# A change to a kernel

A Trainium2 kernel in raw Bass. Each change is traced through the code before it is run; then its result is given, and at the end why.

## The inputs

From the reference program:

~~~python
D_MODEL = 1024
BATCH = 1
SEQ = 512
DEPTH = 2
N_MIXERS = 2
N_CONV_LAYERS = (DEPTH + 1) // 2
N_ATTN_LAYERS = DEPTH // 2
CONV_WIDTH = 3
N_HEADS = 16
HEAD_DIM = D_MODEL // N_HEADS
GRID_W = 64
WIN_H_MAX = 8
WIN_W = 16
D_FF = 4 * D_MODEL
NORM_EPS = 1e-6
kernel_name = "hybrid_shortconv_natten2d_encoder"
_drawn_inputs = setup_inputs
def setup_inputs(seed: int = 0) -> dict:
    key = jax.random.key(seed)
    ks = jax.random.split(key, 16)
    d = D_MODEL
    f32 = jnp.float32
    nrm = lambda k, shp, s: jax.random.normal(k, shp, f32) * s
    return {
        "x": nrm(ks[0], (BATCH, SEQ, d), 1.0),
        "norm_mix": 1.0 + nrm(ks[1], (DEPTH, d), 0.05),
        "conv_w_in": nrm(ks[2], (N_CONV_LAYERS, d, 3 * d), d ** -0.5),
        "conv_w": nrm(ks[3], (N_CONV_LAYERS, CONV_WIDTH, d), CONV_WIDTH ** -0.5),
        "conv_w_out": nrm(ks[4], (N_CONV_LAYERS, d, d), d ** -0.5),
        "attn_w_qkv": nrm(ks[5], (N_ATTN_LAYERS, d, 3 * d), d ** -0.5),
        "attn_rpb": nrm(ks[6], (N_ATTN_LAYERS, N_HEADS, 2 * WIN_H_MAX - 1, 2 * WIN_W - 1), 0.5),
        "attn_w_o": nrm(ks[7], (N_ATTN_LAYERS, d, d), d ** -0.5),
        "norm_mlp": 1.0 + nrm(ks[8], (DEPTH, d), 0.05),
        "mlp_w_up": nrm(ks[9], (DEPTH, d, D_FF), d ** -0.5),
        "mlp_w_down": nrm(ks[10], (DEPTH, D_FF, d), D_FF ** -0.5),
        "norm_final": 1.0 + nrm(ks[11], (d,), 0.05),
    }
def setup_inputs(seed=0):
    import zlib
    import numpy as np
    out = dict(_drawn_inputs(seed))
    spreads = {}
    factors = {}
    for name, (base, spread) in spreads.items():
        noise = np.random.default_rng([zlib.crc32(name.encode()), seed]).standard_normal(out[name].shape)
        drawn = base * np.exp(spread * noise) if base else spread * noise
        out[name] = __import__('jax').numpy.asarray(drawn.astype(out[name].dtype))
    for name, factor in factors.items():
        out[name] = (out[name] * factor).astype(out[name].dtype)
    return out
~~~

## The kernel

This version passes the check below. Parts that the changes do not touch are left out, as marked.

~~~python
import concourse.bass as bass
from concourse import mybir
from contextlib import ExitStack
P = 128
D = 1024
SEQ = 512
KT = D // P
HEADS = 16
HD = D // HEADS
ROWS, GW, WIN = 8, 64, 16
CHUNKS = 4
EPS = 1e-6
MLP_UNITS = 22 + 28 * (CHUNKS - 1)
W_CV = 0
W_B = 16
# ... lines 16 to 22 stand in the diff
SLOTS = 4
X_SLOTS = 4
NORMAL = ("P1", "P2", "P6", "P5", "P7", "P3", "P4")
# ... lines 26 to 33 stand in the diff
STARTS = (0, 1, CHUNKS + 1)
BY_UNIT = (0, 1, CHUNKS + 1)
FIRST_BANK = {"P1": 0, "P6": 0, "P7": 0, "P4": 0, "P5": 2, "P3": 2, "P2": 4}
UP_BANK = {"P1": 6, "P6": 6, "P7": 6, "P4": 6, "P5": 2, "P3": 2, "P2": 0}
X_SLOT_OF = {"P1": 0, "P2": 1, "P6": 2, "P5": 3}
# ... lines 39 to 50 left out
MATRIX = [(W_OUT, LAST, False)]
# ... lines 52 to 58 left out
Y_ROLES = ("Y11", "Y12", "Y21", "Y22")
# ... lines 60 to 66 left out
        elif s in (1, SEQ_ATTN):
# ... lines 68 to 81 left out
KEYS = [(0, 24), (8, 31), (24, 31), (40, 24)]
HALVES = [(0, 1), (3, 2)]
# ... lines 84 to 89 left out
def up_unit(n, m):
    return mlp_first(n, 0) + m
# ... lines 92 to 98 stand in the diff
        return W_OUT + 8 + w - W_V
# ... lines 100 to 105 stand in the diff
def by_block(tc):
    return [t for t in range(N_SECOND) if t not in BY_UNIT].index(tc)
# ... lines 108 to 113 left out
def adds_after(tc, name):
    order = order_of(tc)
# ... lines 116 to 118 left out
def first_bank(tc, name):
    return 2 if name == "P4" and tc in ENDS else FIRST_BANK[name]
def x_index(tc, pos):
# ... lines 122 to 128 stand in the diff
    with ctx:
        def sb(name, shape, dt=f32):
            return ctx.enter_context(nc.sbuf_tensor(name, shape, dt))
        def sem(name):
            return ctx.enter_context(nc.semaphore(name))
        xs = sb("xs", [P, 4, D])
        a_h = sb("a_h", [P, KT, SEQ], f32r)
        a_l = sb("a_l", [P, KT, SEQ], f32r)
# ... lines 137 to 139 left out
        wh_all = sb("w_h", [P, SLOTS, D], f32r)
        wl_all = sb("w_l", [P, SLOTS, D], f32r)
        hx = sb("hx", [P, 8 * D], f32r)
        big = sb("big", [P, 18 * D])
# ... lines 144 to 157 left out
        def second_form(t, w):
            return t[:, w % SLOTS, :].rearrange("p (k n) -> p k n", k=2)
        hraw = big[:, 0:4096].rearrange("p (k t) -> p k t", k=KT)
        S1 = big[:, 4096:5120].rearrange("p (k t) -> p k t", k=4)
        S2 = big[:, 5120:6144].rearrange("p (k t) -> p k t", k=4)
# ... lines 163 to 165 left out
        def block4(ap):
            return ap.rearrange("p (k t) -> p k t", k=4)
# ... lines 168 to 188 left out
        v_tile = [big[:, 6144 + D * t:6144 + D * (t + 1)] for t in range(4)]
# ... lines 190 to 197 left out
        h_h = hx[:, 0:4096].rearrange("p (k t) -> p k t", k=KT)
        h_l = hx[:, 4096:8192].rearrange("p (k t) -> p k t", k=KT)
        h_raw = big[:, 8192:10240].rearrange("p (k t) -> p k t", k=4)
# ... lines 201 to 206 stand in the diff
        def wo_part(name, low):
            if name in ("P5", "P6", "P3"):
                return s_part({"P5": "S1", "P6": "S2", "P3": "S4"}[name], low)
            k, t = {"P1": (0, 256), "P7": (0, 0), "P4": (4, 0), "P2": (4, 256)}[name]
# ... lines 211 to 218 left out
        banks = ctx.enter_context(nc.psum_tensor("bank", [P, 4096], f32))
        bank = [banks[:, 512 * b:512 * b + 512] for b in range(8)]
        def up_pair(name):
            return block4(banks[:, 512 * UP_BANK[name]:512 * UP_BANK[name] + 1024])
        score, tposed, attn_out = [bank[2:4], [bank[1], bank[7]]], bank[4:6], bank[6]
        attn_last = bank[7]
        sums, spread = bank[7][:, 0:4], bank[6]
        def norm_banks(n, half):
# ... lines 227 to 237 stand in the diff
            first, width = (0 if n == 0 else ROWS * KEYS[HALVES[half][0]][1]), ROWS * KEYS[HALVES[half][n]][1]
            return slice(first, first + width)
        def prob_at(half, par_, n):
            at = score_at(half, n)
            offset = par_ * PROB_W // 2
# ... lines 243 to 249 stand in the diff
        xs_in = sem("xs_in")
        par_in = sem("par_in")
        gb_in = sem("gb_in")
        y_first = {role: sem(f"{role}_first") for role in Y_ROLES}
        y_in = {role: sem(f"{role}_in") for role in Y_ROLES}
# ... lines 255 to 272 left out
        w_split = sem("w_split")
        unit_done = sem("unit_done")
        tile_done = sem("tile_done")
        taken = sem("taken")
        chain = sem("chain")
# ... lines 278 to 285 left out
        a_hi = sem("a_hi")
        a_ready = sem("a_ready")
# ... lines 288 to 309 left out
        out_ready = sem("out_ready")
        out_act = sem("out_act")
# ... lines 312 to 319 stand in the diff
        neg_ready = sem("neg_ready")
        exp_done = sem("exp_done")
# ... lines 322 to 332 left out
        s3_hi = sem("s3_hi")
        s3_lo = sem("s3_lo")
# ... lines 335 to 345 stand in the diff
        def tap(n, m):
            return par[:, (5 + n) * KT + m:(5 + n) * KT + m + 1]
        def loaded(q, role):
            return (y_in[role], 16 * q) if q else (y_first[role], 16)
        def source(w):
# ... lines 351 to 356 left out
            role, there, count = {"P1": ("Y11", *loaded(q, "Y11")), "P2": ("Y21", *loaded(q, "Y21")),
# ... lines 358 to 361 left out
        def a_place(n, half):
            return KT + 2 * KT * (n - 1) + KT * half
# ... lines 364 to 367 left out
        def block_count(tc, name):
            order = order_of(tc)
# ... lines 370 to 375 left out
        def _(sp):
            sp.dma_start(par[:], small).then_inc(par_in, 16)
            for k in range(KT):
# ... lines 379 to 396 stand in the diff
                        for t in range(4):
                            sp.dma_start(xs[:, t, :], x_tok[t]).then_inc(xs_in, 16)
            def load_matrix(q, roles=LOAD_ORDER):
                before = {at: role for role, at in ROOMS[q - 1].items()}
                for role in roles:
                    was = before[ROOMS[q][role]]
                    if q == SEQ_ATTN:
                        sp.wait_ge(pv_done, 2 * KT)
                        sp.wait_ge(s_lo["S4"], 2)
                    elif was != "free":
                        sp.wait_ge(w_split, part_end(q - 1, LAST_USE[was]))
# ... lines 408 to 439 left out
        def _(pool):
# ... lines 441 to 466 left out
            for role in LOAD_ORDER:
                pool.dma_start(room[ROOMS[0][role]], blocks[0, Y_ROLES.index(role)]).then_inc(y_first[role], 16)
            pool.dma_start(gb[:], gains).then_inc(gb_in, 16)
            pool.wait_ge(rows_in, 16 * ROWS)
            pool.wait_ge(masked_out, 16 * KT)
            for c in range(WIN):
                for blk in (0, 1, 3):
                    col = WIN * blk + c
                    start = min(max(col - WIN // 2, 0), GW - WIN)
                    at, first = start - KEYS[blk][0], start - col + WIN - 1
# ... lines 477 to 504 stand in the diff
                        pool.dma_start(v_shift[s - 1][HD:P, f], v_tile[s][0:HD, f]).then_inc(v_in, 16)
                    pool.dma_start(v_shift[s][0:HD, f], v_tile[s][HD:P, f]).then_inc(v_in, 16)
# ... lines 507 to 526 left out
        def _(pe):
            def three(dst, sh, sl, mh, ml, start, stop, again=False):
                nc.tensor.matmul(dst, sh, mh, start=start, stop=False, skip_group_check=again)
                nc.tensor.matmul(dst, sh, ml, start=False, stop=False, skip_group_check=again)
                return nc.tensor.matmul(dst, sl, mh, start=False, stop=stop, skip_group_check=again)
            def unit(w, b, half=None, ready=None, ks=range(KT)):
                wh, wl = first_form(wh_all, w), first_form(wl_all, w)
                cols = slice(0, SEQ) if half is None else slice(256 * half, 256 * half + 256)
                pe.wait_ge(w_split, w + 1)
                for k in ks:
                    if ready is not None:
                        pe.wait_ge(a_ready, ready + max(k + 1, 2))
                    last = three(bank[b][:, cols], wh[:, k, :], wl[:, k, :], a_h[:, k, cols], a_l[:, k, cols],
                                 k == 0, k == KT - 1, half is not None)
                if half != 0 and KT - 1 in ks:
                    last.then_inc(unit_done, 1)
# ... lines 543 to 551 left out
            def second(tc):
                order = order_of(tc)
                for pos, name in enumerate(order):
# ... lines 555 to 578 left out
                    xh, xl = x_part(tc, pos, False), x_part(tc, pos, True)
                    def step(k, t):
                        wh, wl = second_form(wh_all, w + k // 2), second_form(wl_all, w + k // 2)
# ... lines 582 to 607 left out
            def up_seven(n, c):
                q = 7 * n + 2 * c
                tb = 3 * n + c - 1
                first, order, _ = MATRIX[q]
                for pos, name in enumerate(order):
# ... lines 613 to 631 left out
                    dst = up_pair(name)
                    for u in range(2):
                        w = first + 2 * pos + u
                        wh, wl = second_form(wh_all, w), second_form(wl_all, w)
# ... lines 636 to 643 left out
            def mlp(n):
# ... lines 645 to 651 left out
                for m in range(4, KT):
                    pe.wait_ge(relu_done, 8 * n + m - 1)
                    unit(up_unit(n, m), up_bank(n, m))
                second(1 + CHUNKS * n)
# ... lines 656 to 676 stand in the diff
                    keys = slice(ROWS * c0, ROWS * (c0 + nk))
                    for q, k in ((q_h, k_h), (q_h, k_l), (q_l, k_h)):
# ... lines 679 to 683 left out
            def prob_transposes(half, j):
                if j == 0:
                    pe.wait_ge(banks_zero, 2)
# ... lines 687 to 697 left out
            def values(half, j):
# ... lines 699 to 707 left out
                for n, b in enumerate(HALVES[half]):
                    for c in range(2):
                        for par_ in range(2):
# ... lines 711 to 713 left out
                            dst = attn_last if j == KT - 1 and half else attn_out
# ... lines 715 to 717 left out
            def o_step(name, k, t):
                w = wo_unit(name) + k // 2
                wh, wl = second_form(wh_all, w), second_form(wl_all, w)
                xh, xl = wo_part(name, False), wo_part(name, True)
# ... lines 722 to 765 left out
            for w in range(5, W_OUT):
                if w < 20:
                    pe.wait_ge(taken, w - 3)
                else:
                    pe.wait_ge(h_ready, w - 19)
# ... lines 771 to 791 stand in the diff
                unit(W_QK + 2 * j + 2, q_bank(j + 1), ks=range(0 if j else 2, KT))
                prob_transposes(0, j)
                pe.wait_ge(s_free, 2 * j + 2)
                unit(W_QK + 2 * j + 3, k_bank(j + 1))
# ... lines 796 to 840 left out
        def _(act):
            def hi(w):
                if w >= W_END:
                    return
                src, there, count = source(w)
                act.wait_ge(there, count)
                act.wait_ge(unit_done, w - 3)
                nc.scalar.activation(wh_all[:, w % SLOTS, :], src, ACT.Copy).then_inc(w_hi, 1)
# ... lines 849 to 885 left out
            def a_round(n, half):
                at = slice(256 * half, 256 * half + 256)
                for k in range(KT):
                    act.wait_ge(tr_done, 8 * (n - 1) + 4 * half + k // 2 + 1)
                    src = bank[norm_banks(n, half)[k // 2]][:, 256 * (k % 2):256 * (k % 2) + 256]
                    nc.scalar.activation(a_h[:, k, at], src, ACT.Copy, scale=gain(n, k)).then_inc(a_hi, 1)
            def x_block(tc, name):
                pos = pos_of(tc, name)
                if name in ("P5", "P6", "P7", "P3"):
                    act.wait_ge(sb_ready, 4 * by_block(tc) + {"P5": 1, "P7": 2, "P6": 3, "P3": 4}[name])
                else:
                    act.wait_ge(xb_ready, 4 * by_block(tc) + {"P4": 1, "P1": 2, "P2": 4}[name])
                if name != "P4" and pos >= 3:
                    act.wait_ge(unit_done, product_end(tc, pos - 3))
# ... lines 900 to 906 stand in the diff
                act.wait_ge(c_relu, 4 * tb + i + 1)
                nc.scalar.activation(dst, dst, ACT.Square).then_inc(xb_ready, 1)
            def up_seven(n, c):
                tb, tc = 3 * n + c - 1, 1 + CHUNKS * n + c
                first = MATRIX[7 * n + 2 * c][0]
                for pos in range(7):
# ... lines 913 to 916 left out
                    act.wait_ge(unit_done, first + 2 * pos + 2)
# ... lines 918 to 925 left out
                    elif pos == 3:
                        nc.scalar.activation(X_BLOCK["X11"], up_pair("P5"), ACT.Copy).then_inc(up_copy, 1)
# ... lines 928 to 933 left out
                    elif pos == 5:
                        act.wait_ge(c_sum, 3 * tb + 3)
                        relu_square(tb, 2, X_BLOCK["X21"], X_BLOCK["X21"])
                    else:
# ... lines 938 to 945 stand in the diff
                for pos in range(7 if n is None else 5):
                    for u in range(2):
                        hi(first + 2 * pos + u + 4)
# ... lines 949 to 955 stand in the diff
                        if pos < 2:
                            x_rest(tc, pos + 4)
                        if pos == pos_of(tc, "P6"):
# ... lines 959 to 964 left out
                act.wait_ge(adds, adds_after(tc, "P3"))
# ... lines 966 to 982 left out
                for t in range(2):
                    act.wait_ge(adds, adds_after(tc, "P7") + t + 1)
                    squares(n, 2 + t, 0)
                    if n == 4:
                        last_root(t)
                        if t == 0:
                            act.wait_ge(xg_ready, 4)
                            nc.scalar.activation(xn[0], xg[0], ACT.Copy, scale=nrm[:, 5, 0:1]).then_inc(out_act, 1)
# ... lines 991 to 995 left out
                    return
# ... lines 997 to 1002 stand in the diff
                for m in range(KT):
                    w = up_unit(n, m)
                    act.wait_ge(unit_done, w + 1)
                    nc.scalar.activation(hraw[:, m, :], bank[up_bank(n, m)][:], ACT.Relu).then_inc(relu_done, 1)
                    hi(w + 4)
                    act.wait_ge(relu_done, 8 * n + m + 1)
                    nc.scalar.activation(hraw[:, m, :], hraw[:, m, :], ACT.Square).then_inc(h_ready, 1)
# ... lines 1010 to 1015 stand in the diff
                for c in range(1, CHUNKS):
                    up_seven(n, c)
                    second(tc + c)
            act.dma_start(raw_all[:, 0:4 * P], wave[0]).then_inc(first_in[0], 16)
# ... lines 1020 to 1022 left out
            nc.scalar.activation(wave_h[:, :, 0, :], stage(0), ACT.Copy).then_inc(piece_hi, 1)
            act.wait_ge(par_in, 16)
            for k in range(KT):
                act.wait_ge(x_in[k], 16)
                nc.scalar.activation(a_h[:, k, :], xT[:, k, :], ACT.Copy, scale=gain(0, k)).then_inc(a_hi, 1)
# ... lines 1028 to 1033 left out
            nc.scalar.activation(wh_all[:, 0, 0:512], raw_all[:, 0:512], ACT.Copy).then_inc(half_hi, 1)
            act.wait_ge(var_ready, 1)
            nc.scalar.activation(tok[:, 1, :], tok[:, 0, :], ACT.Sqrt).then_inc(std_ready, 1)
            act.wait_ge(unit_done, 1)
            nc.scalar.activation(wh_all[:, 0, 512:1024], raw_all[:, 512:1024], ACT.Copy).then_inc(w_hi, 1)
            for w in range(5, W_B + 4):
                hi(w)
            for m in range(KT):
                hi(W_B + m + 4)
# ... lines 1043 to 1073 stand in the diff
                    for par_ in range(2):
                        for n in range(2):
# ... lines 1076 to 1080 left out
                def evacuate(half):
                    act.wait_ge(t_done, 2 * j + (half + 1))
                    nc.scalar.activation(probT[half][:, 0:512], tposed[0][:], ACT.Copy).then_inc(pt_ready, 1)
# ... lines 1084 to 1151 left out
        def _(dve):
            steps = [0]
            def link(instruction):
                steps[0] = steps[0] + 1
                instruction.then_inc(chain, 1)
                dve.wait_ge(chain, steps[0])
            def lo(w):
                if w >= W_END:
                    return
                s = w % SLOTS
                src, _, _ = source(w)
                dve.wait_ge(w_hi, w + 1)
                nc.vector.tensor_tensor(wl_all[:, s, :], src, wh_all[:, s, :].bitcast(f32), ALU.subtract).then_inc(w_split, 1)
# ... lines 1165 to 1168 left out
            def x_first(tc, m):
                count = m + 1 if m < 5 else 3 * m - 9
                rest(tc, m // 4, slice(m % 4, m % 4 + 1), hraw[:, m:m + 1, 0:256], count)
            def x_sums(tc, k):
                count = 7 + 3 * k if k < 3 else 15
# ... lines 1174 to 1198 left out
                    nc.vector.tensor_tensor(room[at["Y12"]], room[at["Y12"]], room[at["Y11"]], ALU.subtract).then_inc(t_sum, 1)
# ... lines 1200 to 1204 left out
                    nc.vector.tensor_tensor(room[at["T2"]], room[at["Y12"]], room[at["Y22"]], ALU.subtract).then_inc(t_sum, 1)
# ... lines 1206 to 1215 left out
                    link(nc.vector.tensor_tensor(t0, t0, u_part("P1", False).bitcast(f32), ALU.subtract))
                elif i == 2:
                    nc.vector.tensor_tensor(t0, t0, u_part("P1", True).bitcast(f32), ALU.subtract).then_inc(in_sum, 1)
# ... lines 1219 to 1232 left out
            def c_add(tb, i):
                dst, name, copied = (("X22", "P2", 1), ("X11", "P7", 3), ("X21", "P3", 2))[i]
# ... lines 1235 to 1255 left out
            def up_seven(n, c):
                q, tb, tc = 7 * n + 2 * c, 3 * n + c - 1, 1 + CHUNKS * n + c
                first = MATRIX[q][0]
# ... lines 1259 to 1288 left out
            def evict(tc, pos):
# ... lines 1290 to 1295 left out
                if tc not in ENDS:
# ... lines 1297 to 1299 left out
                    dst = xs[:, 2 * half:2 * half + 2, 512 * f:512 * f + 512]
# ... lines 1301 to 1348 left out
            def second(tc):
                first, n = second_first(tc), {0: 1, CHUNKS: 2, 2 * CHUNKS: 4}.get(tc)
                order = order_of(tc)
# ... lines 1352 to 1407 left out
                dve.wait_ge(unit_done, first + 14)
                add(at + 1, 3, 0, 3)
                lo(first + 16)
                variance(n, 1)
# ... lines 1412 to 1417 stand in the diff
                for m in range(KT):
                    w = up_unit(n, m)
                    dve.wait_ge(unit_done, w + 1)
# ... lines 1421 to 1509 left out
            for m in range(KT):
                w = W_B + m
                dve.wait_ge(unit_done, w + 1)
                nc.vector.tensor_tensor(hraw[:, m, :], bank[w % 4][:], hraw[:, m, :], ALU.mult).then_inc(h_ready, 1)
# ... lines 1514 to 1520 left out
                if m > 4:
                    x_sums(0, m - 5)
# ... lines 1523 to 1535 stand in the diff
                dve.wait_ge(bias_in[j % 2], 16 * (j // 2 + 1))
                nc.vector.memset(stat[:, half, 2, :], 0.0)
                for par_ in range(2):
                    for n, b in enumerate(HALVES[half]):
                        q = 2 * par_ + n
                        last = nc.vector.tensor_tensor_reduce(
                            out=prob[half][:, prob_at(half, par_, n)], in0=score[half][par_][:, score_at(half, n)],
                            in1=head_bias[j % 2][:, par_, BIAS_AT[b]:BIAS_AT[b] + ROWS * KEYS[b][1]],
                            scale=1.0, scalar=-3e38, op0=ALU.add, op1=ALU.max,
# ... lines 1545 to 1560 left out
            def evacuate(half, j):
                dve.wait_ge(t_done, 2 * j + (half + 1))
                nc.vector.tensor_copy(probT[half][:, 512:1024], tposed[1][:]).then_inc(pt_ready_o, 1)
            def take_q(j):
                dve.wait_ge(qk_hi, 2 * j + 1)
                nc.vector.scalar_tensor_tensor(out=q_l, in0=bank[q_bank(j)][:], scalar=HD ** -0.5, in1=q_h.bitcast(f32),
                                               op0=ALU.mult, op1=ALU.subtract).then_inc(taken, 1)
# ... lines 1568 to 1577 stand in the diff
                                        ALU.subtract).then_inc(hh_lo, 1)
            def s1_sum(k):
                link(nc.vector.tensor_tensor(s_raw["S1"][:, k, :], attn_out[:, 0:256], s_raw["S1"][:, k, :], ALU.add))
            def s2_sum(k):
                return nc.vector.tensor_tensor(s_raw["S2"][:, k, :], s_raw["S2"][:, k, :], s_raw["S1"][:, k, :], ALU.subtract)
# ... lines 1583 to 1585 left out
                nc.vector.tensor_tensor(s_raw["S4"][:, k, :], src[:, 256:512], s_raw["S2"][:, k, :],
                                        ALU.add).then_inc(attn_free, 1)
# ... lines 1588 to 1595 left out
            def input_sums(j):
                if j < 4:
                    dve.wait_ge(raw_h, j + 1)
                    nc.vector.tensor_tensor(s3_room[:, j, :], h_raw[:, j, 0:256], h_raw[:, j, 256:512],
                                            ALU.subtract).then_inc(s3_ready, 1)
                    dve.wait_ge(hh_hi, j + 1)
                    nc.vector.tensor_tensor(h_l[:, j, 256:512], h_raw[:, j, 256:512], h_h[:, j, 256:512].bitcast(f32),
                                            ALU.subtract).then_inc(hh_lo, 1)
                else:
                    h_rest(j, slice(0, 512))
                    s1_sum(j - 4)
                    link(s2_sum(j - 4))
                    s4_sum(j - 4)
            for j in range(KT - 1):
# ... lines 1610 to 1615 stand in the diff
                    input_sums(j - 1)
                normalise(1, j)
                take_q(j + 1)
                lo(W_QK + 2 * j + 6)
# ... lines 1620 to 1694 left out
def kernel(x, norm_mix, conv_w_in, conv_w, conv_w_out, attn_w_qkv, attn_rpb, attn_w_o, norm_mlp,
# ... lines 1696 to 1702 left out
    def wide(w, rows, cols):
        block = w[2 * P * rows:2 * P * (rows + 1), 512 * cols:512 * (cols + 1)]
        return block.reshape(2, P, 512).transpose(1, 0, 2).reshape(P, 1024)
    def quarters(w):
        return [np.concatenate([wide(w, 2 * a, b), wide(w, 2 * a + 1, b)], axis=1) for a in range(2) for b in range(2)]
    w_in, w_qkv = conv_w_in[0], attn_w_qkv[0]
    order = []
    for m in range(KT):
        order += [units(w_in, 0, KT + m), units(w_in, 0, 2 * KT + m)]
# ... lines 1712 to 1738 stand in the diff
    args = [nc.dram_tensor(name, a.shape, mybir.dt.from_np(a.dtype), kind="ExternalInput").ap()
            for name, a in arrays.items()]
    out = nc.dram_tensor("out", (4, P, D), mybir.dt.float32, kind="ExternalOutput").ap()
    encoder(nc, *args, out)
    got = run_bass_kernel_spmd(nc, [arrays], core_ids=[0]).results[0]["out"]
    return np.ascontiguousarray(got.reshape(GW, ROWS, D).transpose(1, 0, 2).reshape(1, SEQ, D))
~~~

## The check

Each version is built for the chip and then run in the instruction-level simulator with its race detector on. The run must end, and the outputs must be finite and agree with the reference within bounds. A version can fail by a data race, a semaphore race, a deadlock, NaN or inf, wrong values, a read of memory that it has not written, or a refusal by the build. The simulator fills memory that was never written with NaN and refuses most reads of bytes that still belong to an earlier tile.

## Change 1, to the kernel above

~~~diff
--- before.py
+++ after.py
@@ -16,7 +16,7 @@
 W_OUT = 24
 W_MLP0 = 38
 W_V = W_MLP0 + MLP_UNITS
-W_QK = W_V + 8
+W_QK = W_V + 14
 W_WO = W_QK + 16
 W_MLP1 = W_WO + 14
 W_END = W_MLP1 + MLP_UNITS
@@ -26,8 +26,10 @@
 LAST = ("P1", "P2", "P5", "P6", "P3", "P7", "P4")
 INNER = ("P1", "P5", "P6", "P2", "P7", "P3", "P4")
 INNER_LAST = ("P1", "P5", "P6", "P2", "P3", "P7", "P4")
+V_UNIT = {"P1": 0, "P2": 2, "P4": 6, "P5": 8, "P6": 10, "P7": 12, "P3": 14}
+V_BANK = {"P1": 4, "P6": 4, "P7": 4, "P2": 6, "P5": 6, "P3": 6, "P4": 0}
 WO_ORDER = ("P1", "P7", "P4", "P6", "P5", "P2", "P3")
-WO_PART = {"P1": "Y11", "P7": "T3", "P4": "T4", "P6": "T2", "P5": "T1", "P2": "Y21", "P3": "Y22"}
+PART = {"P1": "Y11", "P7": "T3", "P4": "T4", "P6": "T2", "P5": "T1", "P2": "Y21", "P3": "Y22"}
 WO_BANK = {"P1": (0, 2), "P6": (0, 2), "P7": (3, 1), "P4": (3, 1), "P5": (7, 4), "P3": (7, 4), "P2": (5, 6)}
 N_SECOND = 1 + 2 * CHUNKS
 ENDS = (0, CHUNKS, 2 * CHUNKS)
@@ -92,7 +94,7 @@
 def ring_of(w):
     if w < W_OUT:
         return w
-    for first, at in ((W_MLP0, W_OUT), (W_MLP1, W_OUT + 46)):
+    for first, at in ((W_MLP0, W_OUT), (W_MLP1, W_OUT + 52)):
         if first <= w < first + 8:
             return at + w - first
     if W_V <= w < W_MLP1:
@@ -100,6 +102,16 @@
     return None
 def wo_unit(name):
     return W_WO + 2 * WO_ORDER.index(name)
+def qk_unit(j, i):
+    return W_QK + 2 * j + i if j else W_V + 4 + i
+def part_of(w):
+    if W_V <= w < W_V + 16 and w - W_V not in (4, 5):
+        at = w - W_V
+        name = [p for p, first in V_UNIT.items() if first == at - at % 2][0]
+        return 0, PART[name], at % 2
+    if W_WO <= w < W_MLP1:
+        return 1, PART[WO_ORDER[(w - W_WO) // 2]], (w - W_WO) % 2
+    return None
 UNIT_OF_RING = [w for w in range(W_END) if ring_of(w) is not None]
 def by_unit(tc):
     return BY_UNIT.index(tc)
@@ -122,7 +134,7 @@
     return X_SLOT_OF.get(order_of(tc)[pos], pos)
 def product_end(tc, pos):
     return second_first(tc) + 2 * pos + 2
-def encoder(nc, x, x_tok, wave, weights, blocks, wo, small, gains, rpb, out):
+def encoder(nc, x, x_tok, wave, weights, blocks, sevens, small, gains, rpb, out):
     f32, f32r = mybir.dt.float32, mybir.dt.float32r
     ALU, ACT = mybir.AluOpType, mybir.ActivationFunctionType
     ctx = ExitStack()
@@ -201,6 +213,19 @@
         s_raw = {"S1": h_raw[:, :, 0:256], "S2": h_raw[:, :, 256:512], "S4": block4(big[:, 14336:15360])}
         s3_room = s_raw["S4"]
         negated = raw_all[:, 4 * D:6 * D]
+        v_raw = [block4(big[:, 14336 + D * i:15360 + D * i]) for i in range(3)]
+        V_SUM = {"S1": v_raw[1], "S2": v_raw[1], "S3": v_raw[0], "S4": v_raw[2]}
+        V_X = {"X11": (0, 0), "X12": (4, 0), "X21": (0, 256), "X22": (4, 256)}
+        def x_quarter(name, low):
+            k, t = V_X[name]
+            return (a_l if low else a_h)[:, k:k + 4, t:t + 256]
+        def v_part(name, low):
+            if name in ("P1", "P2", "P4"):
+                return x_quarter({"P1": "X11", "P2": "X12", "P4": "X22"}[name], low)
+            at = 2 * D * {"P5": 0, "P6": 1, "P7": 2, "P3": 3}[name] + D * low
+            return block4(hx[:, at:at + D])
+        def v_out(half, f):
+            return big[:, 6144 + 2048 * half:8192 + 2048 * half].rearrange("p (t n) -> p t n", t=2)[:, :, 512 * f:512 * f + 512]
         def s_part(name, low):
             k, t = {"S1": (0, 0), "S2": (4, 0), "S4": (0, 256)}[name]
             return (a_l if low else a_h)[:, k:k + 4, t:t + 256]
@@ -227,11 +252,13 @@
             if n == 3:
                 return [(0, 2, 3, 1), (4, 5, 6, 7)][half]
             return [(4, 5, 6, 7), (2, 3, 0, 1)][half]
-        V_BANKS = [(4, 5, 6, 7), (0, 1, 2, 3)]
+        def v_pair(name):
+            b = 512 * V_BANK[name]
+            return banks[:, b:b + 1024].rearrange("p (t n) -> p t n", t=2)
         def q_bank(j):
-            return 0 if j else 7
+            return 0 if j else 2
         def k_bank(j):
-            return 1 if j else 6
+            return 1 if j else 3
         def up_bank(n, m):
             return norm_banks(2 * n + 1, 0)[m] if m < 4 else 6 + m % 2
         def score_at(half, n):
@@ -243,7 +270,7 @@
             return slice(offset + at.start, offset + at.stop)
         rows_dram = nc.dram_tensor("bias_rows", [HEADS, ROWS, 31, ROWS], f32, kind="Internal").ap()
         bias_dram = nc.dram_tensor("bias_tiles", [P, HEADS, BIAS_W], f32, kind="Internal").ap()
-        wo_sums = nc.dram_tensor("wo_sums", [4, P, 2 * D + 16], f32, kind="Internal").ap()[:, :, 0:2 * D]
+        t_dram = [nc.dram_tensor(f"t_sums{i}", [4, P, 2 * D + 16], f32, kind="Internal").ap()[:, :, 0:2 * D] for i in range(2)]
         raw_in = [sem(f"raw_in{s}") for s in range(4)]
         first_in = [sem(f"first_in{k}") for k in range(KT)]
         x_in = [sem(f"x_in{m}") for m in range(KT)]
@@ -312,8 +339,6 @@
         xg_ready = sem("xg_ready")
         xw_ready = sem("xw_ready")
         stored_act = sem("stored_act")
-        v_got = sem("v_got")
-        v_done = sem("v_done")
         banks_zero = sem("banks_zero")
         s_done = sem("s_done")
         s_free = sem("s_free")
@@ -335,11 +360,16 @@
         s2_last = sem("s2_last")
         s_hi = {name: sem(f"{name}_hi") for name in ("S1", "S2", "S4")}
         s_lo = {name: sem(f"{name}_lo") for name in ("S1", "S2", "S4")}
-        wo_in = sem("wo_in")
-        wo_neg = sem("wo_neg")
-        wo_copy = sem("wo_copy")
-        wo_stored = sem("wo_stored")
-        wo_sum = sem("wo_sum")
+        seven_in = sem("seven_in")
+        negatives = sem("negatives")
+        t_copied = sem("t_copied")
+        t_stored = sem("t_stored")
+        t_made = [sem(f"t_made{i}") for i in range(2)]
+        v_copy = sem("v_copy")
+        v_add = sem("v_add")
+        v_sum = sem("v_sum")
+        v_hi = sem("v_hi")
+        v_lo = sem("v_lo")
         qk_hi = sem("qk_hi")
         def gain(n, m):
             return par[:, n * KT + m:n * KT + m + 1]
@@ -379,18 +409,19 @@
                 sp.dma_start(xT[:, k, :], x[k]).then_inc(x_in[k], 16)
                 if k:
                     sp.dma_start(raw_all[:, 4 * P * k:4 * P * (k + 1)], wave[k]).then_inc(first_in[k], 16)
+            plain = [w for w in UNIT_OF_RING if part_of(w) is None]
             def ring_source(r):
                 w = UNIT_OF_RING[r]
-                if not W_WO <= w < W_MLP1:
-                    return weights[r if w < W_WO else r - 14]
-                pos, u = divmod(w - W_WO, 2)
-                part, at = WO_PART[WO_ORDER[pos]], slice(D * u, D * u + D)
-                return wo[Y_ROLES.index(part)][:, at] if part in Y_ROLES else wo_sums[int(part[1]) - 1][:, at]
+                if part_of(w) is None:
+                    return weights[plain.index(w)]
+                i, part, u = part_of(w)
+                at = slice(D * u, D * u + D)
+                return sevens[i, Y_ROLES.index(part)][:, at] if part in Y_ROLES else t_dram[i][int(part[1]) - 1][:, at]
             def load_ring(first, last):
                 for r in range(first, last):
                     sp.wait_ge(w_split, UNIT_OF_RING[r - 4] + 1)
-                    if UNIT_OF_RING[r] == W_WO:
-                        sp.wait_ge(wo_sum, 16 * 4)
+                    if UNIT_OF_RING[r] in (W_V, W_WO):
+                        sp.wait_ge(t_made[0 if UNIT_OF_RING[r] == W_V else 1], 16 * 4)
                     sp.dma_start(raw_all[:, D * (r % 4):D * (r % 4 + 1)], ring_source(r)).then_inc(raw_in[r % 4], 16)
                     if r == 16:
                         sp.wait_ge(ssq_added, KT - 1)
@@ -477,28 +508,42 @@
                     dst = bias_dram[8 * c:8 * c + 8, :, BIAS_AT[blk] + 8 * at:BIAS_AT[blk] + 8 * at + 128]
                     src = rows_dram[:, :, first:first + WIN, :].rearrange("h r c k -> r h (c k)")
                     pool.dma_start(dst, src).then_inc(tiles_in, 16)
-            pool.dma_start(negated, wo[0]).then_inc(wo_in, 16)
-            for t, role in ((0, "Y12"), (2, "Y11"), (3, "Y21")):
-                pool.dma_start(wo_sums[t], wo[Y_ROLES.index(role)]).then_inc(wo_copy, 16)
-            pool.wait_ge(wo_copy, 16 * 3)
-            pool.wait_ge(wo_neg, 1)
-            pool.dma_start(wo_sums[0], negated, accum_op=ALU.add).then_inc(wo_sum, 16)
-            pool.wait_ge(wo_sum, 16)
-            pool.dma_start(negated, wo[3]).then_inc(wo_in, 16)
+            def negative_in(i, role):
+                pool.dma_start(negated, sevens[i, Y_ROLES.index(role)]).then_inc(seven_in, 16)
+            def t1_made(i):
+                pool.wait_ge(negatives, 2 * i + 1)
+                pool.dma_start(t_dram[i][0], negated, accum_op=ALU.add).then_inc(t_made[i], 16)
+                pool.wait_ge(t_made[i], 16)
+            def t2_made(i):
+                pool.wait_ge(negatives, 2 * i + 2)
+                pool.dma_start(t_dram[i][1], negated).then_inc(t_stored, 16)
+                pool.wait_ge(t_stored, 16 * (i + 1))
+                pool.dma_start(t_dram[i][1], t_dram[i][0], accum_op=ALU.add).then_inc(t_made[i], 16)
+            def t34_made(i):
+                pool.wait_ge(t_made[i], 16 * 2)
+                for t in (2, 3):
+                    pool.dma_start(t_dram[i][t], t_dram[i][1], accum_op=ALU.add).then_inc(t_made[i], 16)
+            negative_in(0, "Y11")
+            for i in range(2):
+                for t, role in ((0, "Y12"), (2, "Y11"), (3, "Y21")):
+                    pool.dma_start(t_dram[i][t], sevens[i, Y_ROLES.index(role)]).then_inc(t_copied, 16)
+            pool.wait_ge(t_copied, 16 * 6)
+            t1_made(0)
+            negative_in(0, "Y22")
+            t2_made(0)
+            negative_in(1, "Y11")
+            t34_made(0)
             add_sums(0)
-            pool.wait_ge(wo_neg, 2)
-            pool.dma_start(wo_sums[1], negated).then_inc(wo_stored, 16)
-            pool.wait_ge(wo_stored, 16)
-            pool.dma_start(wo_sums[1], wo_sums[0], accum_op=ALU.add).then_inc(wo_sum, 16)
-            pool.wait_ge(wo_sum, 16 * 2)
-            for t in (2, 3):
-                pool.dma_start(wo_sums[t], wo_sums[1], accum_op=ALU.add).then_inc(wo_sum, 16)
+            t1_made(1)
+            negative_in(1, "Y22")
+            t2_made(1)
+            t34_made(1)
             for q in range(1, SEQ_ATTN):
                 add_sums(q)
             pool.wait_ge(w_split, second_first(CHUNKS) + 14)
             pool.memset(v_shift[3][HD:P, :], 0.0).then_inc(shift_zero, 1)
             for half in range(2):
-                pool.wait_ge(v_got, 4 * (half + 1))
+                pool.wait_ge(v_add, 3 + half)
                 f = slice(512 * half, 512 * half + 512)
                 for s in range(4):
                     if s:
@@ -656,21 +701,22 @@
                 for c in range(1, CHUNKS):
                     up_seven(n, c)
                     second(1 + CHUNKS * n + c)
-            def values_unit(w, tiles, banks, ready):
-                wh, wl = second_form(wh_all, w), second_form(wl_all, w)
-                pe.wait_ge(w_split, w + 1)
-                i = (w - W_V) % 4
-                for j in range(2):
-                    k = 2 * i + j
-                    if ready is not None:
-                        pe.wait_ge(a_ready, ready + max(k + 1, 4))
-                    for t in tiles:
-                        last = three(bank[banks[t]][:], a_h[:, k, P * t:P * t + P], a_l[:, k, P * t:P * t + P],
-                                     wh[:, j, :], wl[:, j, :], k == 0, k == KT - 1)
-                return last
+            def v_blocks(name, ks):
+                xh, xl = v_part(name, False), v_part(name, True)
+                for k in ks:
+                    w = W_V + V_UNIT[name] + k // 2
+                    wh, wl = second_form(wh_all, w), second_form(wl_all, w)
+                    pe.wait_ge(w_split, w + 1)
+                    for t in range(2):
+                        last = three(bank[V_BANK[name] + t][:], xh[:, k, P * t:P * t + P], xl[:, k, P * t:P * t + P],
+                                     wh[:, k % 2, :], wl[:, k % 2, :], k == 0 and name in ("P1", "P2", "P4", "P5"), k == 3, True)
+                    if k % 2:
+                        last.then_inc(unit_done, 1)
             def scores(half, j):
                 if half == 0:
                     pe.wait_ge(taken, 16 + 2 * (j + 1))
+                elif j == 0:
+                    pe.wait_ge(v_add, 4)
                 pe.wait_ge(s_free, 2 * j)
                 for n, b in enumerate(HALVES[half]):
                     c0, nk = KEYS[b]
@@ -771,21 +817,32 @@
                 unit(w, w % 4)
             second(0)
             mlp(0)
-            for i in range(3):
-                values_unit(W_V + i, (0, 1), V_BANKS[0], a_place(2, 0))
+            pe.wait_ge(a_ready, a_place(2, 0) + 4)
+            v_blocks("P1", range(4))
+            pe.wait_ge(a_ready, a_place(2, 0) + KT)
+            v_blocks("P2", range(2))
             transposes(2, 1)
-            values_unit(W_V + 3, (0, 1), V_BANKS[0], a_place(2, 0)).then_inc(v_done, 1)
-            for i in range(4):
-                values_unit(W_V + i, (2, 3), V_BANKS[0], a_place(2, 1)).then_inc(unit_done, 1)
-            for i in range(4, 8):
-                values_unit(W_V + i, range(4), V_BANKS[1], None).then_inc(unit_done, 1)
-            pe.wait_ge(v_got, 4)
-            unit(W_QK, q_bank(0))
-            unit(W_QK + 1, k_bank(0))
-            pe.wait_ge(v_got, 8)
-            unit(W_QK + 2, q_bank(1), ks=range(2))
+            v_blocks("P2", range(2, 4))
+            unit(qk_unit(0, 0), q_bank(0), ready=a_place(2, 1))
+            unit(qk_unit(0, 1), k_bank(0))
+            v_blocks("P4", range(4))
+            pe.wait_ge(v_add, 1)
+            pe.wait_ge(v_lo, 1)
+            v_blocks("P5", range(4))
+            pe.wait_ge(v_copy, 1)
+            pe.wait_ge(v_lo, 2)
+            v_blocks("P6", range(4))
+            pe.wait_ge(v_copy, 4)
+            pe.wait_ge(v_lo, 3)
+            v_blocks("P7", range(4))
+            pe.wait_ge(v_copy, 3)
+            pe.wait_ge(v_lo, 4)
+            v_blocks("P3", range(4))
             for j in range(KT - 1):
                 scores(0, j)
+                if j == 0:
+                    pe.wait_ge(v_copy, 2)
+                    unit(qk_unit(1, 0), q_bank(1), ks=range(2))
                 scores(1, j)
                 if j:
                     pe.wait_ge(taken, 16 + 2 * j + 1)
@@ -900,7 +957,7 @@
                 nc.scalar.activation(x_part(tc, pos, False), block_source(tc, pos), ACT.Copy).then_inc(xb_hi, 1)
             def in_round(n, i):
                 act.wait_ge(in_sum, 4 * n + i + 1)
-                act.wait_ge(wo_stored, 16)
+                act.wait_ge(t_stored, 16 * 2)
                 nc.scalar.activation(u_part(IN_ORDER[i], False), sum_raw[(1, 0, 1, 0)[i]], ACT.Copy).then_inc(in_hi, 1)
             def relu_square(tb, i, src, dst):
                 nc.scalar.activation(dst, src, ACT.Relu).then_inc(c_relu, 1)
@@ -938,8 +995,8 @@
                         relu_square(tb, 3, up_pair("P4"), X_BLOCK["X12"])
                         x_block(tc, "P6")
             def negate(i):
-                act.wait_ge(wo_in, 16 * (i + 1))
-                nc.scalar.activation(negated, negated, ACT.Copy, scale=-1.0).then_inc(wo_neg, 1)
+                act.wait_ge(seven_in, 16 * (i + 1))
+                nc.scalar.activation(negated, negated, ACT.Copy, scale=-1.0).then_inc(negatives, 1)
             def second(tc):
                 first, n = second_first(tc), {0: 1, CHUNKS: 2, 2 * CHUNKS: 4}.get(tc)
                 order = order_of(tc)
@@ -949,7 +1006,7 @@
                         if (pos, u) == (0, 0) and tc in BY_UNIT:
                             x_sums(tc, 3)
                     if tc == 0 and pos == 2:
-                        negate(1)
+                        negate(2)
                     if tc in BY_UNIT:
                         if tc and pos == 4:
                             in_round((tc - 1) // CHUNKS, 2)
@@ -997,6 +1054,8 @@
                 root(n, 1)
                 hi(first + 17)
                 normalised(n, 2)
+                if n == 2:
+                    hi(first + 18)
                 a_round(n, 1)
             def mlp(n):
                 tc = 1 + CHUNKS * n
@@ -1010,6 +1069,8 @@
                     x_first(tc, m)
                     if m > 4:
                         x_sums(tc, m - 5)
+                    if n == 0 and m == 1:
+                        negate(3)
                     if m in (5, 6):
                         in_round(n, m - 5)
                 second(tc)
@@ -1043,31 +1104,46 @@
                 x_first(0, m)
                 if m > 4:
                     x_sums(0, m - 5)
-                if m == 3:
-                    negate(0)
+                if m in (0, 4):
+                    negate(m // 4)
             second(0)
             mlp(0)
-            for i in range(8):
-                hi(W_V + i + 4)
-                if i in (0, 3, 7):
-                    half = 0 if i < 7 else 1
-                    for t in ((0, 1) if i == 0 else (2, 3) if i == 3 else range(4)):
-                        if i == 0:
-                            act.wait_ge(v_done, 1)
-                        else:
-                            act.wait_ge(unit_done, W_V + i + 1)
-                        nc.scalar.activation(v_tile[t][:, 512 * half:512 * half + 512], bank[V_BANKS[half][t]][:],
-                                             ACT.Copy).then_inc(v_got, 1)
             def round_q(j):
-                act.wait_ge(unit_done, W_QK + 2 * j + 1)
+                act.wait_ge(unit_done, qk_unit(j, 0) + 1)
                 nc.scalar.activation(q_h, bank[q_bank(j)][:], ACT.Copy, scale=HD ** -0.5).then_inc(qk_hi, 1)
             def round_k(j):
-                act.wait_ge(unit_done, W_QK + 2 * j + 2)
+                act.wait_ge(unit_done, qk_unit(j, 1) + 1)
                 nc.scalar.activation(k_h, bank[k_bank(j)][:], ACT.Copy).then_inc(qk_hi, 1)
+            def v_got(name, half, f):
+                act.wait_ge(unit_done, W_V + V_UNIT[name] + 2)
+                nc.scalar.activation(v_out(half, f), v_pair(name), ACT.Copy).then_inc(v_copy, 1)
+            def v_round(i):
+                act.wait_ge(v_sum, i + 1)
+                nc.scalar.activation(v_part(("P5", "P6", "P7", "P3")[i], False), V_SUM[("S1", "S2", "S3", "S4")[i]],
+                                     ACT.Copy).then_inc(v_hi, 1)
+            hi(W_V + 5)
+            v_got("P1", 0, 0)
+            hi(W_V + 6)
+            hi(W_V + 7)
+            v_round(0)
             round_q(0)
-            hi(W_QK + 4)
+            hi(W_V + 8)
             round_k(0)
-            hi(W_QK + 5)
+            hi(W_V + 9)
+            v_round(1)
+            hi(W_V + 10)
+            hi(W_V + 11)
+            v_got("P4", 1, 0)
+            v_round(2)
+            hi(W_V + 12)
+            hi(W_V + 13)
+            v_got("P5", 1, 1)
+            v_round(3)
+            hi(W_V + 14)
+            hi(W_V + 15)
+            v_got("P6", 0, 1)
+            for w in range(W_V + 16, W_V + 20):
+                hi(w)
             for j in range(KT):
                 def exps(half):
                     act.wait_ge(neg_ready, 2 * j + (half + 1))
@@ -1412,6 +1488,8 @@
                 inverse_rms(n, 1)
                 normalised(n, 3)
                 lo(first + 17)
+                if n == 2:
+                    lo(first + 18)
                 a_rest(n, 1)
             def mlp(n):
                 tc = 1 + CHUNKS * n
@@ -1523,13 +1601,6 @@
             dve.wait_ge(xs_in, 16 * 4)
             second(0)
             mlp(0)
-            for i in range(8):
-                if i == 4:
-                    dve.wait_ge(v_got, 4)
-                    for b in tposed:
-                        nc.vector.memset(b[:], 0.0).then_inc(banks_zero, 1)
-                if i:
-                    lo(W_V + i + 3)
             def soft_scores(half, j):
                 done = 2 * j + (half + 1)
                 dve.wait_ge(s_done, done)
@@ -1568,10 +1639,54 @@
             def take_k(j):
                 dve.wait_ge(qk_hi, 2 * j + 2)
                 nc.vector.tensor_tensor(k_l, bank[k_bank(j)][:], k_h.bitcast(f32), ALU.subtract).then_inc(taken, 1)
+            def v_plus(name, half, f, count):
+                dve.wait_ge(unit_done, W_V + V_UNIT[name] + 2)
+                dve.wait_ge(v_copy, count)
+                dst = v_out(half, f)
+                nc.vector.tensor_tensor(dst, v_pair(name), dst, ALU.add).then_inc(v_add, 1)
+            def x_raw(i, name):
+                link(nc.vector.tensor_tensor(v_raw[i], x_quarter(name, False).bitcast(f32),
+                                             x_quarter(name, True).bitcast(f32), ALU.add))
+            def v_rest(i):
+                dve.wait_ge(v_hi, i + 1)
+                name = ("P5", "P6", "P7", "P3")[i]
+                nc.vector.tensor_tensor(v_part(name, True), V_SUM[("S1", "S2", "S3", "S4")[i]],
+                                        v_part(name, False).bitcast(f32), ALU.subtract).then_inc(v_lo, 1)
+            lo(W_V + 5)
+            x_raw(0, "X21")
+            x_raw(1, "X22")
+            nc.vector.tensor_tensor(v_raw[1], v_raw[0], v_raw[1], ALU.add).then_inc(v_sum, 1)
+            lo(W_V + 6)
+            v_plus("P2", 0, 0, 1)
+            v_rest(0)
+            lo(W_V + 7)
+            x_raw(2, "X11")
             take_q(0)
-            lo(W_QK + 3)
+            dve.wait_ge(v_lo, 1)
+            nc.vector.tensor_tensor(v_raw[1], v_raw[2], v_raw[1], ALU.subtract).then_inc(v_sum, 1)
+            lo(W_V + 8)
             take_k(0)
-            lo(W_QK + 4)
+            nc.vector.tensor_tensor(v_raw[0], v_raw[0], v_raw[2], ALU.subtract).then_inc(v_sum, 1)
+            lo(W_V + 9)
+            v_rest(1)
+            dve.wait_ge(v_sum, 3)
+            x_raw(2, "X12")
+            lo(W_V + 10)
+            nc.vector.tensor_tensor(v_raw[2], v_raw[2], v_raw[1], ALU.add).then_inc(v_sum, 1)
+            lo(W_V + 11)
+            v_rest(2)
+            lo(W_V + 12)
+            v_rest(3)
+            for w in range(W_V + 13, W_V + 16):
+                lo(w)
+            v_plus("P7", 1, 1, 3)
+            v_plus("P7", 1, 0, 3)
+            dve.wait_ge(v_add, 3)
+            for b in tposed:
+                nc.vector.memset(b[:], 0.0).then_inc(banks_zero, 1)
+            lo(W_V + 16)
+            lo(W_V + 17)
+            v_plus("P3", 0, 1, 4)
             def h_rest(j, at, src=attn_out):
                 dve.wait_ge(hh_hi, j + 1 + at.start // 256)
                 nc.vector.tensor_tensor(h_l[:, j, at], src[:, at], h_h[:, j, at].bitcast(f32),
@@ -1610,6 +1725,8 @@
                 soft_scores(0, j)
                 soft_scores(1, j)
                 normalise(0, j)
+                if j == 0:
+                    lo(W_QK + 4)
                 lo(W_QK + 2 * j + 5)
                 evacuate(0, j)
                 if j:
@@ -1712,27 +1829,26 @@
     order += [units(w_in, 0, m) for m in range(KT)]
     order += [units(mlp_w_up[0], 0, m) for m in range(KT)]
     w_v = w_qkv[:, 2 * D:]
-    order += [wide(w_v, i, b) for b in range(2) for i in range(4)]
     for j in range(KT):
         order += [units(w_qkv, 0, j), units(w_qkv, 0, KT + j)]
     order += [units(mlp_w_up[1], 0, m) for m in range(KT)]
     weights = np.stack(order)
     wave = np.stack(order[:4]).reshape(4, P, KT, P).transpose(2, 1, 0, 3).reshape(KT, P, 4 * P)
-    sevens = [conv_w_out[0]]
+    halved = [conv_w_out[0]]
     for n in range(2):
         for c in range(CHUNKS):
             if c:
                 up = mlp_w_up[n][:, D * c:D * (c + 1)]
-                sevens.append(np.concatenate([up[:, 512:], up[:, :512]], axis=1))
-            sevens.append(mlp_w_down[n][D * c:D * (c + 1)])
-    blocks = np.stack([np.stack(quarters(w)) for w in sevens])
+                halved.append(np.concatenate([up[:, 512:], up[:, :512]], axis=1))
+            halved.append(mlp_w_down[n][D * c:D * (c + 1)])
+    blocks = np.stack([np.stack(quarters(w)) for w in halved])
     x_tok = x[0].reshape(ROWS, GW, D).transpose(1, 0, 2).reshape(4, P, D)
     x_t = x[0].reshape(ROWS, GW, D).transpose(2, 1, 0).reshape(KT, P, SEQ)
     vectors = [norm_mix[0], norm_mlp[0], norm_mix[1], norm_mlp[1], norm_final, *conv_w[0]]
     small = np.stack(vectors).reshape(8, KT, P).transpose(2, 0, 1).reshape(P, 8 * KT)
     gains = np.broadcast_to(norm_final, (P, D))
     arrays = {"x": x_t, "x_tok": x_tok, "wave": wave, "weights": weights, "blocks": blocks,
-              "wo": np.stack(quarters(attn_w_o[0])), "small": small,
+              "sevens": np.stack([np.stack(quarters(w)) for w in (w_v, attn_w_o[0])]), "small": small,
               "gains": gains, "rpb": attn_rpb[0].transpose(0, 2, 1)}
     arrays = {name: np.ascontiguousarray(a) for name, a in arrays.items()}
     nc = bacc.Bacc("TRN2", target_bir_lowering=False, num_devices=1, dynamic_dma_scratch_size=8192)
~~~

### Trace

1. Hunks in order, without judgement.
- Constants: W_QK becomes W_V+14; V_UNIT, V_BANK and PART are added.
- `ring_of` offset 46 becomes 52; `qk_unit` and `part_of` are new.
- `encoder`: `sevens` replaces `wo`; `v_raw` (big 14336 to 17408), `v_part` (hx), `v_out` (big 6144 to 10240) and `v_pair` are added; q_bank(0)=2, k_bank(0)=3.
- DRAM `t_dram`; semaphores seven_in, negatives, t_copied, t_stored, t_made, v_copy, v_add, v_sum, v_hi, v_lo; v_got and v_done go.
- SP: ring source and the t_made wait. Pool: two T builds, and v_add waits before v_in.
- PE: `v_blocks`, its schedule, the partial qk unit moved into j=0.
- ACT: four negates, hi(first+18), v_got and v_round. DVE: lo(first+18), v_plus, x_raw, v_rest, late memset.
- Host: order, `halved`, `sevens`.

2. Unit numbers. W_V=38+106=144 and W_QK=158. The V units take offsets 0-3 and 6-15, qk(0) takes 4 and 5, and qk(1,0) is W_QK+2=W_V+16. W_WO=W_V+30, so 30+14=44 ring entries follow the eight of MLP0: 8+44=52, matching `W_OUT + 52`. `plain.index(w)` meets w_in 24, mlp0 8, qk 16, mlp1 8, which is the host's order. The callers of load_ring are left out.

3. Algebra. T1=Y12-Y11; `t_dram[i][1]` = -Y22+T1; entry 2 = Y12-Y22; entry 3 = Y21-Y22+T1. DVE makes S1=X21+X22, X11-S1, X21-X11 and X12+X11-S1. P6 and P7 each carry two minus signs that cancel, and P4 carries the one that C21 wants. Outputs: (0,0)=P1+P2, (1,1)=P5+(P1+P6+P7), (1,0)=P4 plus the same, (0,1)=(P1+P6)+(P5+P3). These are the four Winograd quarters, so the values fit.

4. Could the Pool chain stall? negate(0) at m=0 needs seven_in 16. t1_made(0) waits negatives 1, and t_made 16 frees `negated` for Y22. negate(1) at m=4 waits 32, and t_stored 16 precedes the third load. negate(2), in second(0) pos 2, needs 48, issued before add_sums(0). negate(3), at mlp(0) m=1, needs 64 after add_sums(0), which second(0) itself consumes. in_round first runs at m=5 and waits t_stored 32. t_made[i] passes 16, 32, 64 with a wait at each dependency. No cycle shows; the inside of add_sums is left out.

5. PSUM on entry. Half 0 of norm 2 sits in banks 4-7, two k blocks per bank. P1 writes 4 and 5 after `a_place(2, 0) + 4`; P2 writes 6 and 7 after +KT. transposes(2,1) use 2,3,0,1. qk(0,0) writes bank 2 after ready+2, and after its last k all half-1 blocks are consumed, which releases 3, 0 and 1.

6. PSUM reuse. P5 into 6,7 waits v_add 1 (P2 evicted). P6 adds into 4,5 with start False after v_copy 1. P7 waits v_copy 4, the P6 copy. P3 waits v_copy 3, the P5 copy. ACT's copy order is P1, P4, P5, P6, so the counts name the right events. Start flags clear bits only at P1, P2, P4 and P5; the Trainium skill's PSUM page says a matmul without first_mm adds where bits are set, so P6, P7 and P3 accumulate. scores(1,0) uses banks 1 and 7: v_copy 4 covers bank 1 and `pe.wait_ge(v_add, 4)` covers bank 7. Banks 4 and 5 are zeroed after v_add 3. Every overlap here has a closing wait.

7. Deadlock walk. hi(w) needs unit w-4 done. hi(W_V+4) needs P1's first unit, which PE runs before transposes(2,1). Middle: lo(W_V+12) needs hi(12), hence P5's first unit, which needs v_add 1 and v_lo 1, both earlier on DVE. v_rest(3) needs v_round(3), hence P5 complete, not lo(13). Last: v_plus("P3") needs unit_done W_V+16, and lo(15) precedes it. ACT's hi(16..19) and DVE's lo(16), lo(17), then lo(W_QK+4) at j=0, meet `W_QK + 2*j + 5` without a gap. The schedule runs to its end.

8. v_in. f=0 needs (0,0) and (1,0), which are adds 1 and 3; f=1 needs adds 2 and 4. `pool.wait_ge(v_add, 3 + half)` fits.

9. DVE scratch. Is v_raw[1] overwritten too early? `dve.wait_ge(v_lo, 1)` covers the v_rest read, and v_hi inside v_rest covers ACT's. v_raw[2] is rewritten after v_sum 3. v_sum 4 reads v_raw[1], finished by v_sum 2. Closed. Both waits stand although other DVE instructions lie between, so the code does not rely on distance for same-engine ordering. Other tenants of big 15360 to 17408 are left out.

10. Reads of a_l by DVE. `x_raw(0, "X21")` reads `a_h` and `a_l` at k 0-3, columns 256:512; "X22" reads k 4-7. The low halves are written by DVE itself in `a_rest(n, 1)`, the last call of second(4), signalled through a_ready. Which wait orders that write before the read? Between them stands `lo(W_V + 5)`, waiting w_hi W_V+6. ACT posts that from hi(W_V+5), whose unit wait is unit_done W_V+2, i.e. P1. P1 waited only `a_place(2, 0) + 4`, which is half 0. ACT's a_round(2,1) orders a_h and the transposes, not DVE's subtraction. The first PE wait on a_place(2,1) is in qk(0,0), and DVE meets its effect only at take_q, after the sums.

11. Does another line repair it? x_raw's `link` waits after its own instruction, so it cannot protect x_raw(0)'s read. mlp(1)'s other code is too late. The body of a_rest is left out, but a_place's KT counts per half and PE's `ready + k + 1` waits show plain a_ready increments; a wait inside it cannot be excluded. The Trainium skill's VectorE page says the DRAIN does not make a same-engine read-after-write safe and that a semaphore is needed, though it also measured one intervening op removing the stale read. In timing, then, the values are probably right, while the ordering is not stated by any printed wait. By contrast X11 and X12 are covered: v_plus("P2") waited W_V+4, behind `a_place(2, 0) + KT`.

12. Weighing. Numbering, algebra, banks, Pool chain and handshakes close. The remaining exposed access is x_raw(0) and x_raw(1) reading half 1 of a_l after a_rest with no a_ready wait on DVE. That absence holds on every schedule, so the race detector is expected to report it first, as unordered SBUF accesses; a hidden wait in a_rest would turn this into a pass.

Verdict before the run: it fails with a data race (chance of passing: 35 in 100).

### Result

The version failed with a data race.

~~~text
RaceCondition: Single-core race (core 0)
READ(a_l) without proper synchronization with prior op WRITE(a_l) which is DVE instruction #503, but this READ is only synchronized with DVE instructions through #500.
Prior Instruction I-10342 : DVE TensorScalarPtr wait:S[a_hi]>=34 out=[dt.float32r@a_l_set+256:[[4096, 128], [1, 256]]] in=[dt.float32@bank_set+1024:[[4096, 128], [1, 256]], dt.float32@par_set+16:[[64, 128], [1, 1]], dt.float32@a_h_set+256:[[4096, 128], [1, 256]]] op0=AluOpType.mult reverse0=False op1=AluOpType.subtract reverse1=False apply_transpose=False is_tensor_scalar_addr=False is_scalar_tensor_tensor=True is_tensor_tensor_scan=False negate_second_output=False  update:S[a_ready]++1
Current Instruction I-10359 : DVE TensorTensor out=[dt.float32@big_set+14336:[[18432, 128], [1, 1024]]] in=[dt.float32@a_h_set+256:[[4096, 128], [512, 4], [1, 256]], dt.float32@a_l_set+256:[[4096, 128], [512, 4], [1, 256]]] op=AluOpType.add  update:S[chain]++1
~~~

## Trying a fix

Step 10 found this fault. The prior write, #503 with `a_hi` 34, is `a_rest(n, 1)` at k 0; the current read is `x_raw(0, "X21")`, ordered only through #500. Both sums need `a_ready` at `a_place(2, 1) + KT`, 32+8=40, before the first one.

~~~diff
--- before.py
+++ after.py
@@ -1654,4 +1654,5 @@
                                         v_part(name, False).bitcast(f32), ALU.subtract).then_inc(v_lo, 1)
             lo(W_V + 5)
+            dve.wait_ge(a_ready, a_place(2, 1) + KT)
             x_raw(0, "X21")
             x_raw(1, "X22")
~~~

Count 40 takes in all eight low-half writes of half 1, so X21 and X22 are ordered, and X11 and X12 also follow. The increments come from earlier Vector instructions, so the wait should not deadlock; the count matches the one the PE uses for k 7. The remaining risk is a second fault behind the first, likeliest in `big` from 14336 to 17408, whose other tenants are partly left out. Chance of passing: 74 in 100.

The patched version passed the check.

The run confirms that one wait, at 40, closes the reported race, and the check found no second fault behind it; the patched version was not run on a chip. It is real ordering, and every part of the change stays. "Both sums need" it is too wide: the `link` after the first sum already orders the second. The first reads only k 0 to 3, for which `a_place(2, 1) + 4`, that is 36, would do.

## Why change 1 failed

The deciding rule comes from the message: for the race detector, program order on the DVE is not synchronization; a DVE read of what the DVE wrote needs a wait whose chain covers that write, or an explicit drain.

Before the change the DVE made no such sums for the values product. The values product on PE read this half of `a_l`, behind its own `a_ready` waits in `values_unit`.

On a chip (not run), the Trainium skill's VectorE page says DRAIN does not make such a read safe, but measured that one intervening DVE op removes the stale read. The subtraction in `lo(W_V + 5)` intervenes, so harm is unlikely.

The trace in hindsight. Step 10 decided it: it followed `lo(W_V + 5)` back to half 0 only and found the first wait on half 1 too late for the sums. Recounted and standing: 8+44 = 52 in step 2, the copy order P1, P4, P5, P6 in step 6, and hi(W_V+5) needing `unit_done` W_V+2. The result settles step 11's doubt about a wait hidden in `a_rest`: the write is not covered. Step 12 went too far in also naming x_raw(1): the message counts synchronization through an instruction number, and the `link` in x_raw(0) makes the DVE wait for an instruction later than every write of `a_rest(n, 1)`, so only the first read is exposed. The last clause of step 9 is false: two waits that stand do not show that the code never relies on distance, and the first sum had nothing but the distance of `lo(W_V + 5)` behind the writes it reads. Steps 4 and 9 lean partly on left-out code, the body of add_sums and other tenants of `big`; the patched version, which differs by one wait, raised nothing there.

To carry over. When an added DVE read consumes what an earlier DVE instruction wrote, look for an explicit drain between them or a wait on that writer's own semaphore at a count that takes in the write; any other wait counts only if its chain passes through that very write or a later compute instruction of the same engine, here half 1 rather than half 0.
